# Attention start-up reordered: context item first, cached-key transpose moved earlier, PSUM waits per bank, and an earlier expert weight load

A Trainium2 kernel in raw Bass, reviewed for correctness before it was run.

## The reference

~~~python
import math
import jax, jax.numpy as jnp
from jax import lax
import numpy as np
D_MODEL = 1024
BATCH = 1
SEQ = 128
DEPTH = 1
DEC_BATCH = 1
DEC_SEQ = 512
PAST_LEN = 128
GRID_W = 64
N_HEADS = 8
QK_DIM = 64
V_DIM = 2 * QK_DIM
QK_COLS = N_HEADS * 2 * QK_DIM
V_COLS = N_HEADS * V_DIM
AXIS_DIM = QK_DIM // 2
ROPE_BASE = 10000.0
CONV_W = D_MODEL
CONV_K = 3
N_GROUPS = 4
EXPERTS_PER_GROUP = 4
N_EXPERTS = N_GROUPS * EXPERTS_PER_GROUP
TOP_K = 2
D_EXPERT = 512
Q_BLOCK = 128
IN_COLS = 3 * CONV_W + 2 * QK_COLS + V_COLS + 2 * D_MODEL
EPS = 1e-6
kernel_name = "hybrid_diffusion_conv_diffattn_hmoe_step"
def rms_norm(x, g):
    xf = x.astype(jnp.float32)
    xf = xf * lax.rsqrt(jnp.mean(xf * xf, axis=-1, keepdims=True) + EPS)
    return xf.astype(x.dtype) * g
def short_conv3(u, w):
    up = jnp.pad(u, ((0, 0), (1, 1), (0, 0)))
    return w[0] * up[:, :-2] + w[1] * up[:, 1:-1] + w[2] * up[:, 2:]
def axial_rope(x):
    n_tok = x.shape[1]
    rows = n_tok // GRID_W
    pos_row = jnp.repeat(jnp.arange(rows, dtype=jnp.float32), GRID_W)
    pos_col = jnp.tile(jnp.arange(GRID_W, dtype=jnp.float32), rows)
    inv_freq = 1.0 / (ROPE_BASE ** (jnp.arange(0, AXIS_DIM, 2, dtype=jnp.float32) / AXIS_DIM))
    half = AXIS_DIM // 2
    def rot(xa, pos):
        ang = pos[:, None] * inv_freq[None, :]
        cos = jnp.cos(ang)[None, :, None, None, :].astype(xa.dtype)
        sin = jnp.sin(ang)[None, :, None, None, :].astype(xa.dtype)
        x1, x2 = xa[..., :half], xa[..., half:]
        return jnp.concatenate([x1 * cos - x2 * sin, x1 * sin + x2 * cos], axis=-1)
    return jnp.concatenate([rot(x[..., :AXIS_DIM], pos_row), rot(x[..., AXIS_DIM:], pos_col)], axis=-1)
def diff_attention(q, k, v, lam):
    b, lq = q.shape[0], q.shape[1]
    nblk = lq // Q_BLOCK
    scale = 1.0 / math.sqrt(QK_DIM)
    qb = q.reshape(b, nblk, Q_BLOCK, N_HEADS, 2, QK_DIM).transpose(1, 0, 2, 3, 4, 5)
    def one_block(qblk):
        s = jnp.einsum('bqhcd,bkhcd->bchqk', qblk, k).astype(jnp.float32) * scale
        p = jax.nn.softmax(s, axis=-1)
        a = p[:, 0] - lam * p[:, 1]
        return jnp.einsum('bhqk,bkhv->bqhv', a.astype(v.dtype), v)
    o = lax.map(one_block, qb)
    return o.transpose(1, 0, 2, 3, 4).reshape(b, lq, N_HEADS, V_DIM)
def hier_moe(h, w_grp, b_grp, w_exp, b_exp, w1, w3, w2):
    shp = h.shape
    t = h.reshape(-1, shp[-1])
    g_logit = (t @ w_grp + b_grp).astype(jnp.float32)
    g_prob = jax.nn.softmax(g_logit, axis=-1)
    _, g_idx = lax.top_k(g_logit, 1)
    g_p = jnp.take_along_axis(g_prob, g_idx, axis=-1)
    e_logit = (t @ w_exp + b_exp).astype(jnp.float32).reshape(-1, N_GROUPS, EXPERTS_PER_GROUP)
    e_sel = jnp.take_along_axis(e_logit, g_idx[:, :, None], axis=1)[:, 0]
    top_v, top_i = lax.top_k(e_sel, TOP_K)
    w_top = jax.nn.softmax(top_v, axis=-1) * g_p
    expert_id = g_idx * EXPERTS_PER_GROUP + top_i
    combine = jnp.sum(jax.nn.one_hot(expert_id, N_EXPERTS, dtype=jnp.float32) * w_top[..., None], axis=1)
    combine = combine.astype(t.dtype)
    y = jnp.zeros_like(t)
    for e in range(N_EXPERTS):
        he = jax.nn.silu(t @ w1[e]) * (t @ w3[e])
        y = y + combine[:, e:e + 1] * (he @ w2[e])
    return y.reshape(shp)
def layer_forward(x, mod, is_latent, ctx_k, ctx_v, lam, lam_init,
                  norm1_g, w_in, conv_w, w_conv_out, q_norm_g, k_norm_g, subln_g,
                  w_attn_out, w_o, norm2_g, w_grp, b_grp, w_exp, b_exp, w1, w3, w2):
    b, l = x.shape[0], x.shape[1]
    shift1, scale1, gate1, shift2, scale2, gate2 = jnp.split(mod, 6, axis=-1)
    h = rms_norm(x, norm1_g) * (1 + scale1) + shift1
    z = h @ w_in
    sizes = [CONV_W, CONV_W, CONV_W, QK_COLS, QK_COLS, V_COLS, D_MODEL]
    idx = list(np.cumsum(sizes))
    cb, cc, cx, q, k, v, gc, ga = jnp.split(z, idx, axis=-1)
    y_conv = (cb * short_conv3(cc * cx, conv_w)) @ w_conv_out
    q = rms_norm(q.reshape(b, l, N_HEADS, 2, QK_DIM), q_norm_g)
    k = rms_norm(k.reshape(b, l, N_HEADS, 2, QK_DIM), k_norm_g)
    v = v.reshape(b, l, N_HEADS, V_DIM)
    if is_latent:
        q = axial_rope(q)
        k_lat = axial_rope(k)
        k_all = jnp.concatenate([k_lat, ctx_k], axis=1)
        v_all = jnp.concatenate([v, ctx_v], axis=1)
    else:
        k_all, v_all = k, v
    o = diff_attention(q, k_all, v_all, lam)
    o = rms_norm(o, subln_g) * (1.0 - lam_init)
    y_attn = o.reshape(b, l, V_COLS) @ w_attn_out
    mixed = jax.nn.sigmoid(gc) * y_conv + jax.nn.sigmoid(ga) * y_attn
    x = x + gate1 * (mixed @ w_o)
    h2 = rms_norm(x, norm2_g) * (1 + scale2) + shift2
    x = x + gate2 * hier_moe(h2, w_grp, b_grp, w_exp, b_exp, w1, w3, w2)
    return x, k, v
def setup_inputs(seed: int = 0) -> dict:
    key = jax.random.key(seed)
    ks = jax.random.split(key, 32)
    f32 = jnp.float32
    def nrm(k, shape, scale=1.0):
        return jax.random.normal(k, shape, f32) * scale
    d = D_MODEL
    return {
        "x_prompt": nrm(ks[0], (BATCH, SEQ, d)),
        "x_sample": nrm(ks[1], (DEC_BATCH, DEC_SEQ, d)),
        "cache_k": nrm(ks[2], (DEC_BATCH, DEPTH, PAST_LEN, N_HEADS, 2, QK_DIM)),
        "cache_v": nrm(ks[3], (DEC_BATCH, DEPTH, PAST_LEN, N_HEADS, V_DIM)),
        "c": nrm(ks[4], (DEC_BATCH, d)),
        "c_ctx": nrm(ks[5], (d,)),
        "w_ada": nrm(ks[6], (DEPTH, d, 6 * d), d ** -0.5),
        "b_ada": nrm(ks[7], (DEPTH, 6 * d), 0.02),
        "norm1_g": 1.0 + nrm(ks[8], (DEPTH, d), 0.02),
        "w_in": nrm(ks[9], (DEPTH, d, IN_COLS), d ** -0.5),
        "conv_w": nrm(ks[10], (DEPTH, CONV_K, CONV_W), CONV_K ** -0.5),
        "w_conv_out": nrm(ks[11], (DEPTH, CONV_W, d), CONV_W ** -0.5),
        "q_norm_g": 1.0 + nrm(ks[12], (DEPTH, QK_DIM), 0.02),
        "k_norm_g": 1.0 + nrm(ks[13], (DEPTH, QK_DIM), 0.02),
        "lambda_q1": nrm(ks[14], (DEPTH, QK_DIM), 0.1),
        "lambda_k1": nrm(ks[15], (DEPTH, QK_DIM), 0.1),
        "lambda_q2": nrm(ks[16], (DEPTH, QK_DIM), 0.1),
        "lambda_k2": nrm(ks[17], (DEPTH, QK_DIM), 0.1),
        "subln_g": 1.0 + nrm(ks[18], (DEPTH, V_DIM), 0.02),
        "w_attn_out": nrm(ks[19], (DEPTH, V_COLS, d), V_COLS ** -0.5),
        "w_o": nrm(ks[20], (DEPTH, d, d), d ** -0.5),
        "norm2_g": 1.0 + nrm(ks[21], (DEPTH, d), 0.02),
        "w_grp": nrm(ks[22], (DEPTH, d, N_GROUPS), d ** -0.5),
        "b_grp": nrm(ks[23], (DEPTH, N_GROUPS), 0.01),
        "w_exp": nrm(ks[24], (DEPTH, d, N_EXPERTS), d ** -0.5),
        "b_exp": nrm(ks[25], (DEPTH, N_EXPERTS), 0.01),
        "w1": nrm(ks[26], (DEPTH, N_EXPERTS, d, D_EXPERT), d ** -0.5),
        "w3": nrm(ks[27], (DEPTH, N_EXPERTS, d, D_EXPERT), d ** -0.5),
        "w2": nrm(ks[28], (DEPTH, N_EXPERTS, D_EXPERT, d), D_EXPERT ** -0.5),
    }
def reference(x_prompt, x_sample, cache_k, cache_v, c, c_ctx,
              w_ada, b_ada, norm1_g, w_in, conv_w, w_conv_out, q_norm_g, k_norm_g,
              lambda_q1, lambda_k1, lambda_q2, lambda_k2, subln_g, w_attn_out, w_o,
              norm2_g, w_grp, b_grp, w_exp, b_exp, w1, w3, w2):
    xp = x_prompt
    xs = x_sample
    new_k_list = []
    new_v_list = []
    for l in range(DEPTH):
        lam_init = 0.8 - 0.6 * math.exp(-0.3 * l)
        lam = (jnp.exp(jnp.sum((lambda_q1[l] * lambda_k1[l]).astype(jnp.float32)))
               - jnp.exp(jnp.sum((lambda_q2[l] * lambda_k2[l]).astype(jnp.float32)))
               + lam_init)
        mod_ctx = (jax.nn.silu(c_ctx) @ w_ada[l] + b_ada[l])[None, None, :]
        mod_lat = (jax.nn.silu(c) @ w_ada[l] + b_ada[l])[:, None, :]
        shared = (norm1_g[l], w_in[l], conv_w[l], w_conv_out[l], q_norm_g[l], k_norm_g[l],
                  subln_g[l], w_attn_out[l], w_o[l], norm2_g[l], w_grp[l], b_grp[l],
                  w_exp[l], b_exp[l], w1[l], w3[l], w2[l])
        xp, k_ctx, v_ctx = layer_forward(xp, mod_ctx, False, None, None, lam, lam_init, *shared)
        new_k_list.append(k_ctx)
        new_v_list.append(v_ctx)
        xs, _, _ = layer_forward(xs, mod_lat, True, cache_k[:, l], cache_v[:, l], lam, lam_init, *shared)
    new_k = jnp.stack(new_k_list, axis=1)
    new_v = jnp.stack(new_v_list, axis=1)
    return (xp, xs, new_k, new_v)
_drawn_inputs = setup_inputs
def setup_inputs(seed=0):
    import zlib
    import numpy as np
    out = dict(_drawn_inputs(seed))
    spreads = {}
    factors = {'q_norm_g': 6.288,
     'k_norm_g': 2.826,
     'lambda_q1': 8.0,
     'lambda_q2': 4.457,
     'lambda_k2': 3.253,
     'subln_g': 13.319,
     'b_grp': 15.51,
     'b_exp': 14.283,
     'cache_k': 8.0,
     'cache_v': 8.0,
     'norm2_g': 3.943}
    for name, (base, spread) in spreads.items():
        noise = np.random.default_rng([zlib.crc32(name.encode()), seed]).standard_normal(out[name].shape)
        drawn = base * np.exp(spread * noise) if base else spread * noise
        out[name] = __import__('jax').numpy.asarray(drawn.astype(out[name].dtype))
    for name, factor in factors.items():
        out[name] = (out[name] * factor).astype(out[name].dtype)
    return out
~~~

## The kernel before

This version passed the check below.

Parts that the change does not touch are left out, as marked.

~~~python
import math
from contextlib import ExitStack
import numpy as np
import concourse.bass as bass
from concourse import mybir
P = 128
D = 1024
N_LAT = 512
N_CTX = 128
T = N_LAT + N_CTX
NT = T // P
CTX = NT - 1
KT = D // P
HEADS = 8
QK = 64
GROUP_HEADS = 4
GROUPS = HEADS // GROUP_HEADS
GW = GROUP_HEADS * P
KEYS = T
KCOLS = KEYS + N_CTX
EXPERTS = 16
EGROUPS = 4
PER_GROUP = EXPERTS // EGROUPS
FF = 512
SLOTS = 128
SLOT_BITS = 7
CHUNKS = T // SLOTS
CH = 4096
PAIR_ROWS = 1024
PAIRS_ALL = 2 * PAIR_ROWS
W_SLOTS = 4
ACT_TILES = 3
LANE = 64
LAST_PAIR = 5
ADA_PAIRS = [(0, 2), (1, 3), (4, 5), (6, 7), (8, 9), (10, 11)]
EPS = 1e-6
LAM_INIT = 0.8 - 0.6 * math.exp(0.0)
SM_SCALE = 1.0 / math.sqrt(QK)
BIG = 1e30
COL = {}
for _name, _n in (("b_ada", 48), ("g1", 8), ("g2", 8), ("conv", 24), ("subln", 1), ("cT", 16), ("tokid", NT)):
    COL[_name] = (sum(n for _, n in COL.values()), _n)
COLS = sum(n for _, n in COL.values())
ROW = {}
for _name, _n in (("qg", 64), ("kg", 64), ("lam", 256), ("b_route", 20), ("desc", 4), ("ebase", 16)):
    ROW[_name] = (sum(n for _, n in ROW.values()), _n)
ROWS = sum(n for _, n in ROW.values())
TIME = (0, 3, 1, 4, 2)
PAIR_TILES = ((3, 1), (4, 2))
PAIR_OFFSET = (64, 192)
V_AT = (0, 1, 2, 3, 5)
Q, K, V_ROUND = range(3)
def round_start(g, r):
    return 2 * NT * g + NT * r
def is_plain(z):
    return z < NT or z % NT == 0
FEATURES = [("cc", 0), ("cx", 0), ("cb", 0), ("cc", 1), ("cx", 1), ("cb", 1), ("gc", 0), ("gc", 1), ("cv", 0), ("cv", 1), ("ga", 0), ("ga", 1),
            ("at", 0), ("at", 1)]
FCHUNK = {name: j for j, name in enumerate(FEATURES)}
FJOBS = 2 * len(FEATURES)
PRODUCTS = ("p1", "p6", "p7", "p5", "p2", "p3", "p4")
BANKS = 6
HALF = T // 2
def product_done(q, name):
    return len(PRODUCTS) * q + PRODUCTS.index(name) + 1
def chunk_done(j):
    return product_done(2 * j + 1, PRODUCTS[-1])
def product_bank(q, name):
    return (product_done(q, name) - 1) % BANKS
def oT_step(q, step):
    j = len(PRODUCTS) * (q - 2 * FCHUNK[("cc", 1)]) + step
    return j if 0 <= j < 2 * NT else None
CTX_AT = 8
ITEMS = GROUP_HEADS * (NT - 1) + 1
def item(n):
    m = n % ITEMS
    return None if m == CTX_AT else divmod(m - (m > CTX_AT), NT - 1)
def long_items(n):
    return n - n // ITEMS - (n % ITEMS > CTX_AT)
def psum_jobs():
    def xT(k):
        return ("xT", k, "dve" if k % 2 == 0 else "act")
    def T(z):
        return [("qkT", z, "act")]
    def products(m, a, *inside):
        jobs = []
        for name in PRODUCTS:
            jobs.append(("prod", (m, a, name), "act" if name == "p1" else "dve"))
            for after, more in inside:
                if after == name:
                    jobs += more
        return jobs
    jobs = [("ada", 0, "act"), xT(1), ("adaT", 0, "dve"), xT(0), xT(3), ("ada", 1, "act"), xT(2), ("adaT", 1, "dve")]
    jobs += [xT(k) for k in (5, 4, 7, 6)]
    for g in range(GROUPS):
        z = round_start(g, Q)
        if g == 0:
            for zz in range(NT):
                jobs.append(("qk", zz, "dve"))
                if zz:
                    jobs += T(zz - 1)
            jobs.append(("ada", 2, "act"))
        else:
            jobs += [("qk", z, "dve")] + products(3, 0, ("p3", T(z))) + products(3, 1, ("p2", T(z + 1)))
        z = round_start(g, K)
        jobs.append(("qk", z, "dve"))
        if g == 0:
            jobs += T(z - 1) + [("adaT", 2, "dve")] + products(1, 0, ("p3", T(z))) + [("ada", 3, "act")]
            jobs += products(1, 1, ("p7", [("adaT", 3, "dve")]), ("p2", T(z + 1)))
        else:
            jobs += T(z - 3) + products(4, 0, ("p1", T(z - 2)), ("p5", T(z - 1)), ("p3", T(z)))
            jobs += products(4, 1, ("p2", T(z + 1)))
        jobs += [("vA", g, "act")] + T(z + 2)
        if g == 0:
            jobs.append(("ada", 4, "act"))
        jobs += products(3 * g + 2, 0, ("p1", T(z + 3)), ("p7", [("adaT", 4, "dve")] if g == 0 else []), ("p5", T(z + 4)))
        jobs.append(("kcT", g, "act"))
    for j in range(2 * NT):
        if j:
            jobs.append(("x2T", j - 1, "act"))
        if j >= 4 and j % 2 == 0:
            jobs.append(("rank", (j - 4) // 2, "dve"))
        jobs.append(("wo", j, "dve"))
        if j >= 2 and j % 2 == 0:
            jobs.append(("route", (j - 2) // 2, "dve"))
    last = NT - 1
    jobs += [("rank", last - 1, "dve"), ("x2T", 2 * last + 1, "act"), ("route", last, "dve"), ("rank", last, "dve")]
    return jobs + [("count", 0, "dve")]
JOBS = psum_jobs()
INDEX = {(kind, n): j for j, (kind, n, _) in enumerate(JOBS)}
EMPTIED = []
_count = {"dve": 0, "act": 0}
for _, _, _who in JOBS:
    _count[_who] += 1
    EMPTIED.append((_who, _count[_who]))
def job_bank(j):
    if j < INDEX[("qk", 0)]:
        return 2 * (j % 4)
    if j < INDEX[("wo", 0)]:
        return (j - INDEX[("qk", 0)]) % 8
    return 2 * ((j - INDEX[("wo", 0)]) % 4)
def banks_of(j):
    return {job_bank(j), job_bank(j) + 1} if j < INDEX[("qk", 0)] else {job_bank(j)}
FREED_BY = [sorted({max(i for i in range(j) if bank in banks_of(i)) for bank in banks_of(j) if any(bank in banks_of(i) for i in range(j))})
            for j in range(len(JOBS))]
PAIRS = 4
ORDER = [PER_GROUP * (k % EGROUPS) + k // EGROUPS for k in range(EXPERTS)]
XG = 4
def build(nc, io):
    f32, i32, u32 = mybir.dt.float32, mybir.dt.int32, mybir.dt.uint32
    ALU, ACT, AX = mybir.AluOpType, mybir.ActivationFunctionType, mybir.AxisListType.X
    mult, add, sub = ALU.mult, ALU.add, ALU.subtract
    with ExitStack() as ctx:
        def sb(name, cols, dt=f32, rows=P):
            return ctx.enter_context(nc.sbuf_tensor(name, [rows, cols], dt))
        def sem(name):
            return ctx.enter_context(nc.semaphore(name))
# ... lines 158 to 163 left out
        ident = sb("ident", P)
        ones = sb("ones", P)
        tri = sb("tri", P)
        silu_c = sb("silu_c", 16)
# ... lines 168 to 187 left out
        idxc = sb("slot_now", 4, u32)
        unused = sb("unused", 3)
        smc = sb("context_softmax_stats", 32)
        comb = sb("pair_weights", 2 * NT)
# ... lines 192 to 194 left out
        psum = ctx.enter_context(nc.psum_tensor("psum", [P, 4096], f32))
        def psum_at(off):
            return psum[:, off:off + 512]
        Z = 10240
# ... lines 199 to 227 left out
        u2, u3 = at(Z + 16640, HALF), at(Z + 16960, HALF)
        p1, c22 = ropeC[:, 0:HALF], ropeS[:, 0:HALF]
        gate1 = at(Z + 10240, 2048).rearrange("p (v n) -> p v n", v=2)
        t_wo = at(Z + 16256, 512)
# ... lines 232 to 303 left out
        s_ws, s_kept = sem("qkv_weight_sums_made"), sem("tile_rows_kept")
        s_vprod, s_vp1, s_vread = sem("value_product_done"), sem("value_first_copied"), sem("value_product_read")
        s_lastTp, s_lastT = sem("last_probs_transposed"), sem("last_probsT_copied")
        s_aTp, s_aT, s_pv, s_o = sem("probs_transposed"), sem("probsT_copied"), sem("pv_done"), sem("o_copied")
# ... lines 308 to 331 left out
        s_acc, s_put = [sem(f"rows_gathered{b}") for b in range(2)], [sem(f"rows_put_back{b}") for b in range(2)]
        s_wgu = [sem(f"gate_up_loaded{b}") for b in range(2)]
        s_wd = [sem(f"down_loaded{b}") for b in range(2)]
        s_ofx, s_ofw, s_ofy, s_ofst = sem("more_tokens_gathered"), sem("more_weights_loaded"), sem("more_rows_put"), sem("more_rows_confirmed")
        s_outx = sem("x2_stored")
        block = ctx.enter_context(nc.Block())
        def emptied(eng, j):
            who, count = EMPTIED[j]
            eng.wait_ge(s_emptied[who], count)
        def job_done(eng, kind, n):
            eng.wait_ge(s_job, INDEX[(kind, n)] + 1)
        def job_psum(kind, n):
            bank = 512 * job_bank(INDEX[(kind, n)])
            return psum[:, bank:bank + 512 * len(banks_of(INDEX[(kind, n)]))]
        def product_psum(q, name):
            bank = 512 * product_bank(q, name)
            return psum[:, bank:bank + HALF]
        def v_psum(name):
            bank = 3072 + 512 * (PRODUCTS.index(name) % 2)
            return psum[:, bank:bank + 256]
        def tile_tokens(block_, i):
            if i == 0:
                return block_.rearrange("p k (s t) -> p k s t", s=2)[:, :, :, 0:64]
            lo = (None, 64, 192, 384, 512)[i]
            return block_[:, :, lo:lo + P]
        def kept_count(z):
            return 4 * (z // NT - 1) + z % NT
        def kept(tile):
            return v_sb[:, V_AT[tile], :]
        def more_chunks(eng, body):
            eng.wait_ge(s_meta, 1)
            total = eng.value_load(meta[0:1, 32:33], min_val=0, max_val=EXPERTS * CHUNKS)
            with eng.If(total > 0):
                with eng.Fori(0, EXPERTS) as e:
                    count = eng.value_load(meta[0:1, bass.ds(e, 1)], min_val=0, max_val=T)
                    base = eng.value_load(meta[0:1, bass.ds(e + 16, 1)], min_val=0, max_val=EXPERTS * CHUNKS)
                    with eng.Fori(1, CHUNKS) as c:
# ... lines 369 to 371 left out
        def _(sp):
# ... lines 373 to 407 left out
            load_pair(4)
            job_done(sp, "prod", (1, 1, "p4"))
            load_round(1, Q)
            sp.wait_ge(s_vprod, len(PRODUCTS))
            load_round(1, K)
            job_done(sp, "prod", (3, 1, "p4"))
            load_round(1, V_ROUND)
            def mod_row(dst, r):
                return sp.dma_start(dst, rows_dram[8 * r:8 * (r + 1), :].rearrange("a b -> (a b)").unsqueeze(0).to_broadcast([P, D]))
            def load_feature(j):
# ... lines 418 to 420 left out
                if j == 0:
                    job_done(sp, "prod", (4, 1, "p4"))
                elif j == 1:
                    sp.wait_ge(s_vprod, len(PRODUCTS) * GROUPS)
                else:
                    sp.wait_ge(s_fp, chunk_done(j - 2))
# ... lines 427 to 444 left out
                mod_row(gate1[:, v, :], v).then_inc(s_g1rows, 16)
            sp.wait_ge(s_fp, chunk_done(FCHUNK[("at", 1)]))
            for lane, n in enumerate(ADA_PAIRS[LAST_PAIR]):
                sp.dma_start(late_slot[lane], chunk_src(("ada", n))).then_inc(s_latew, 16)
            def load_gate_up(e, b):
                for j, w in enumerate((io["w1"], io["w3"])):
                    sp.dma_start(gu_slot[2 * b + j].rearrange("p (k n) -> p k n", k=KT), up_src(w, e)).then_inc(s_wgu[b], 16)
            def load_down(e, b):
                sp.dma_start(down[b].rearrange("p (k n) -> p k n", k=4), down_src(e)).then_inc(s_wd[b], 16)
            for i in range(NT - 1):
                sp.wait_ge(s_x2, 2 * i + 2)
                sp.dma_start(io["y_sample"][P * i:P * (i + 1), :], x_sb[:, D * i:D * (i + 1)]).then_inc(s_outx, 16)
                sp.wait_ge(s_h2, i + 1)
                sp.dma_start(h2_dram[P * i:P * (i + 1), :], h2[:, i, :]).then_inc(s_h2out, 16)
            job_done(sp, "wo", 2 * NT - 1)
            load_gate_up(ORDER[0], 0)
            sp.wait_ge(s_h2, NT)
            sp.dma_start(h2_dram[P * CTX:P * NT, :], h2[:, CTX, :]).then_inc(s_h2out, 16)
            sp.wait_ge(s_xg[0], 16)
            sp.dma_start(io["y_prompt"], x_sb[:, D * CTX:D * NT]).then_inc(s_outx, 16)
            sp.wait_ge(s_late, 1)
            load_gate_up(ORDER[1], 1)
            load_down(ORDER[0], 0)
            emptied(sp, INDEX[("wo", 2 * NT - 1)])
            load_down(ORDER[1], 1)
            sp.wait_ge(s_h2out, 16 * NT)
            for k in range(1, EXPERTS):
                if k + 1 < EXPERTS:
                    sp.wait_ge(s_gu, k)
                    load_gate_up(ORDER[k + 1], (k + 1) % 2)
                if 2 <= k:
                    sp.wait_ge(s_d, 2 * k - 2)
                    load_down(ORDER[k], k % 2)
            def more(e, c, k):
                sp.wait_ge(s_d, k * 2 + 2 * EXPERTS)
                for j, w in enumerate((io["w1"], io["w3"])):
                    sp.dma_start(gu_slot[j].rearrange("p (k n) -> p k n", k=KT), up_src(w, e)).then_inc(s_ofw, 16)
                sp.dma_start(down[0].rearrange("p (k n) -> p k n", k=4), down_src(e)).then_inc(s_ofw, 16)
            more_chunks(sp, more)
            job = sp.value_load(meta[0:1, 32:33], min_val=0, max_val=EXPERTS * CHUNKS)
            sp.wait_ge(s_outx, 16 * NT)
# ... lines 486 to 493 left out
        def _(pool):
            steps = [0]
            def link(ins):
                steps[0] += 1
                ins.then_inc(s_pool, 1)
                pool.wait_ge(s_pool, steps[0])
            nc.gpsimd.memset(ones[:, :], 1.0).then_inc(s_const, 1)
            link(nc.gpsimd.memset(ident[:, :], 0.0))
            nc.gpsimd.affine_select(out=ident[:, :], in_=ident[:, :], compare_op=ALU.not_equal, fill=1.0, base=0,
# ... lines 503 to 518 left out
            def rope(z):
# ... lines 520 to 523 left out
                if zz == 0:
                    if g == 0:
                        job_done(pool, "ada", 1)
                    else:
                        emptied(pool, INDEX[("kcT", g - 1)])
                        pool.wait_ge(s_pv, ITEMS * g)
                    pool.dma_start(kc, io["cache_k"][:, GW * g:GW * (g + 1)]).then_inc(s_kc[g], 16)
# ... lines 531 to 551 left out
            for g in range(GROUPS):
                for r in (Q, K):
                    m = 3 * g + r + 1
                    for part in range(NT):
                        rope(round_start(g, r) + part)
                        if part < 4:
                            if part == 0 and m == 4:
                                pool.wait_ge(s_vprod, len(PRODUCTS))
                            if part == 0 and m == 5:
                                job_done(pool, "prod", (3, 1, "p4"))
                            round_sum(m, part)
                if g == 0:
                    job_done(pool, "prod", (1, 1, "p4"))
                    for step in range(4):
                        round_sum(3, step)
            for j in range(len(FEATURES)):
                if j == 0:
                    job_done(pool, "prod", (4, 1, "p4"))
                elif j == 1:
                    pool.wait_ge(s_vprod, len(PRODUCTS) * GROUPS)
                    pool.wait_ge(s_fp, product_done(0, "p1"))
                else:
                    pool.wait_ge(s_fp, chunk_done(j - 2))
                pool.wait_ge(s_fw[j % 2], 16 * (j // 2 + 1))
                for step in range(4):
                    weight_sum(raw_slot[j % 2], sum_slot[j % 2], step, s_fs, 4 * j)
            def gather(b, index, signal):
                nc.gpsimd.indirect_dma_start(xg[b], None, h2_dram, bass.IndirectOffsetOnAxis(ap=index, axis=0)).then_inc(signal, 16)
            def take_rows(b, lat, ctx_, signal):
                nc.gpsimd.indirect_dma_start(acc_lat[b], None, io["y_sample"], bass.IndirectOffsetOnAxis(ap=lat, axis=0),
# ... lines 582 to 641 left out
        def _(act):
            A = nc.scalar.activation
# ... lines 644 to 657 left out
            act.wait_ge(s_cols, 16)
            A(silu_c[:, :], col("cT"), ACT.Silu).then_inc(s_silu, 1)
            act.wait_ge(s_silu, 1)
            act.wait_ge(s_lanes, 1)
# ... lines 662 to 703 left out
            def first_copy(m, a):
                if (m, a) == (3, 0):
                    act.wait_ge(s_vread, 6)
                elif (m, a) != (1, 0):
                    emptied(act, INDEX[("prod", (m, 0, "p4") if a else (m - 1, 1, "p4"))])
                evict("prod", (m, a, "p1"), first_p, job_psum("prod", (m, a, "p1"))[:, 0:256])
            for g in range(GROUPS):
# ... lines 711 to 752 left out
                qkT_copy(z + 4)
                evict("kcT", g, kT[:, :, N_LAT:KEYS], job_psum("kcT", g)[:, 0:GW].rearrange("p (h t) -> p h t", h=GROUP_HEADS))
                def probs_T(n):
                    act.wait_ge(s_aTp, n + 1)
# ... lines 757 to 762 left out
                def exps(n, fifth):
# ... lines 764 to 766 left out
                    S = psum[:, 1536 * (n % 2):1536 * (n % 2 + 1)]
# ... lines 768 to 784 left out
                exps(start, False)
                emptied(act, INDEX[("prod", (3 * g + 2, 0, "p4"))])
                act.wait_ge(s_vprod, len(PRODUCTS) * g + 1)
                A(first_p, v_psum("p1"), ACT.Copy).then_inc(s_vp1, 1)
                exps(start + 1, False)
                exps(start + 2, False)
                act.wait_ge(s_vread, 6 * g + 5)
                act.dma_start(io["new_v"][:, GW * g:GW * (g + 1)], v_sb[:, 5, :]).then_inc(s_nv, 16)
                for m in range(2, ITEMS + 2):
# ... lines 794 to 814 left out
            def feature_job(q):
                kind, c = FEATURES[q // 2]
                n0 = 4 * c + q % 2
                act.wait_ge(s_fp, product_done(q, "p1"))
                if q:
                    act.wait_ge(s_fuse, q)
                A(p1, product_psum(q, "p1"), ACT.Copy).then_inc(s_fc, 1)
                oT_copies(q, range(0, 7))
                if kind in ("gc", "ga"):
# ... lines 824 to 847 left out
            A(g_exp, g_less, ACT.Exp)
            A(e_exp, e_less, ACT.Exp).then_inc(s_rexp, 1)
            def tokens_T(k):
                act.wait_ge(s_T, k + 1)
                A(xgT.rearrange("p k s -> p (k s)"), psum[:, 0:1024], ACT.Copy).then_inc(s_xgT, 1)
            def gate(k):
                act.wait_ge(s_gu, k + 1)
                A(sg, psum[:, 1024:1536], ACT.Silu).then_inc(s_sg, 1)
            def hidden_T(k):
                act.wait_ge(s_HT, k + 1)
                A(hhT.rearrange("p k s -> p (k s)"), psum[:, 2048:2560], ACT.Copy).then_inc(s_hhT, 1)
            act.wait_ge(s_late, 1)
            A(late_rows, late_psum, ACT.Copy).then_inc(s_late_rows, 1)
            tokens_T(0)
            act.wait_ge(s_late_packT, 1)
            A(late_rowsT, late_rows_psum[0:16, 0:P], ACT.Copy).then_inc(s_late_copied, 1)
            act.wait_ge(s_late_copied, 1)
            act.dma_start(rows_dram[48:64, :], late_rowsT).then_inc(s_late_out, 16)
            act.wait_ge(s_late_out, 16)
            for v in range(2):
                act.dma_start(gate2[:, v, :], rows_dram[48 + 8 * v:56 + 8 * v, :].rearrange("a b -> (a b)").unsqueeze(0)
                              .to_broadcast([P, D])).then_inc(s_g2rows, 16)
            gate(0)
            tokens_T(1)
            hidden_T(0)
            with act.Fori(1, EXPERTS - 1) as e:
                gate(e)
                tokens_T(e + 1)
                hidden_T(e)
            gate(EXPERTS - 1)
            hidden_T(EXPERTS - 1)
            def more(e, c, k):
                tokens_T(k + EXPERTS)
                gate(k + EXPERTS)
                hidden_T(k + EXPERTS)
            more_chunks(act, more)
        @block.vector
        def _(dve):
            V = nc.vector
# ... lines 887 to 903 left out
            def ada_copy(p):
                job_done(dve, "adaT", p)
                made = job_psum("adaT", p)[:, 0:512].rearrange("p (t l v) -> p l t v", t=4, v=2)
                for lane, n in enumerate(ADA_PAIRS[p]):
                    last = V.tensor_tensor(mod[:, 8 * n:8 * n + 8].rearrange("p (n v) -> p n v", v=2), made[:, LANE // 2 * lane],
                                           col("b_ada")[:, 4 * n:4 * n + 4].unsqueeze(2).to_broadcast([P, 4, 2]), add)
                last.then_inc(s_emptied["dve"], 1)
            def first_scale(p):
                ada_copy(p)
                emptied(dve, INDEX[("adaT", p)])
                V.scalar_tensor_tensor(out=a1[:, 8 * p:8 * p + 8].rearrange("p (k v) -> p k v", v=2),
                                       in0=mod[:, 16 + 8 * p:24 + 8 * p].rearrange("p (k v) -> p k v", v=2), scalar=1.0,
# ... lines 916 to 936 left out
            C = ropet[:, 0:256].rearrange("p (i d) -> p i d", i=4)
            S = ropet[:, 256:512].rearrange("p (i x a f) -> p i x a f", i=4, x=2, a=2)
# ... lines 939 to 951 left out
            def qk_norm(z):
# ... lines 953 to 966 left out
                if is_plain(z):
                    ins.then_inc(s_emptied["dve"], 1)
                    emptied(dve, INDEX[("qk", z)])
                else:
                    link(ins)
# ... lines 972 to 984 left out
            def read_product(m, a, name, out, value):
                job_done(dve, "prod", (m, a, name))
                V.tensor_tensor(out, job_psum("prod", (m, a, name))[:, 0:256], value, add).then_inc(s_emptied["dve"], 1)
                emptied(dve, INDEX[("prod", (m, a, name))])
            def products_start(m, a):
# ... lines 990 to 1006 left out
            def value_read(g, name, out, value, last=True):
                dve.wait_ge(s_vprod, len(PRODUCTS) * g + PRODUCTS.index(name) + 1)
                ins = V.tensor_tensor(out, v_psum(name), value, add)
                if last:
                    ins.then_inc(s_vread, 1)
                    dve.wait_ge(s_vread, 6 * g + ("p6", "p7", "p5", "p2", "p3", "p4").index(name) + 1)
            for g in range(GROUPS):
                z = round_start(g, Q)
# ... lines 1015 to 1153 left out
            def feature_job(q, between):
# ... lines 1155 to 1169 left out
                dve.wait_ge(s_fc, q + 1)
                read("p6", u2, p1).then_inc(s_fev, 1)
                between(0)
                dve.wait_ge(s_fev, 6 * q + 1)
                read("p7", u3, u2).then_inc(s_fev, 1)
                between(1)
                dve.wait_ge(s_fev, 6 * q + 2)
                read("p5", block(n1, HALF, T, c22), u3)
                read("p5", u2, u2).then_inc(s_fev, 1)
                dve.wait_ge(s_fev, 6 * q + 3)
                if factor is not None:
# ... lines 1181 to 1184 left out
                if factor is not None:
                    times(n0, 0, 0, HALF, p1).then_inc(s_fuse, 1)
                else:
                    dve.sem_inc(s_fuse, 1)
                read("p3", block(n0, HALF, T, u2), u2).then_inc(s_fev, 1)
                dve.wait_ge(s_fev, 6 * q + 5)
                if factor is not None:
                    ins = times(n0, 0, HALF, T, u2)
                if kind == "at":
                    link(ins)
                    V.tensor_tensor(mixT[:, n0, :], mixT[:, n0, :], merged[:, n0, :], add)
                    V.tensor_tensor(mixT[:, n1, HALF:T], mixT[:, n1, HALF:T], merged[:, n1, HALF:T], add)
                read("p4", block(n1, 0, HALF, u3), u3).then_inc(s_fev, 1)
                dve.wait_ge(s_fev, 6 * q + 6)
                if factor is not None:
# ... lines 1200 to 1435 left out
        def _(pe):
# ... lines 1437 to 1452 left out
            def ada_T(p):
                ps = open_job("adaT", p)
                emptied(pe, INDEX[("ada", p)])
                for t in range(4):
                    last = tr(ps[:, P * t:P * (t + 1)], ada_rows[p % 2][:, P * t:P * (t + 1)], ident[:, :])
# ... lines 1458 to 1482 left out
            def tok_job(kind, n, m, i):
                ps = open_job(kind, n)
                pe.wait_ge(s_raw[m % 2], 16 * (m // 2 + 1))
                for k in range(KT):
                    if (kind, n) == ("qk", 0):
                        emptied(pe, INDEX[("xT", k)])
                    w = raw_slot[m % 2][:, k, :]
                    if i == 0:
# ... lines 1491 to 1496 left out
            def product_mm(ps, m, a, name):
# ... lines 1498 to 1502 left out
                def token_sum(s):
                    return th[:, s, :, off:off + P]
                x_, w_ = {"p1": (tokens(0, 0), block(0, 0)), "p6": (token_sum(1), made[:, 1]), "p7": (token_sum(2), made[:, 2]),
                          "p5": (token_sum(0), made[:, 0]), "p2": (tokens(1, 0), block(0, 1)), "p3": (tokens(1, 1), made[:, 3]),
                          "p4": (token_sum(3), block(1, 1))}[name]
                for k in range(4):
                    last = mm(ps[:, 0:256], x_[:, k, :], w_[:, k, :], start=(k == 0), stop=(k == 3))
                return last
            def product(m, a, *names):
                pe.wait_ge(s_th, 4)
                pe.wait_ge(s_ws, 4 * m)
                for name in names:
                    product_mm(open_job("prod", (m, a, name)), m, a, name).then_inc(s_job, 1)
            def qk_T(z):
                ps = open_job("qkT", z)
# ... lines 1518 to 1521 left out
            for g in range(GROUPS):
# ... lines 1523 to 1529 left out
                else:
                    tok_job("qk", z, 3, 0)
                    product(3, 0, "p1", "p6", "p7", "p5", "p2", "p3")
                    qk_T(z)
                    product(3, 0, "p4")
                    product(3, 1, "p1", "p6", "p7", "p5", "p2")
                    qk_T(z + 1)
                    product(3, 1, "p3", "p4")
                z = round_start(g, K)
                m = 3 * g + 1
                tok_job("qk", z, m, 0)
                if g == 0:
                    qk_T(z - 1)
                    ada_T(2)
                    product(m, 0, "p1", "p6", "p7", "p5", "p2", "p3")
                else:
                    qk_T(z - 3)
                    product(m, 0, "p1")
                    qk_T(z - 2)
                    product(m, 0, "p6", "p7", "p5")
                    qk_T(z - 1)
                    product(m, 0, "p2", "p3")
                qk_T(z)
                product(m, 0, "p4")
                if g == 0:
                    ada(3)
                product(m, 1, "p1", "p6", "p7")
                if g == 0:
                    ada_T(3)
                product(m, 1, "p5", "p2")
                qk_T(z + 1)
                product(m, 1, "p3", "p4")
                tok_job("vA", g, m + 1, 0)
                qk_T(z + 2)
                if g == 0:
                    ada(4)
                product(m + 1, 0, "p1")
                qk_T(z + 3)
                product(m + 1, 0, "p6", "p7")
                if g == 0:
                    ada_T(4)
                product(m + 1, 0, "p5")
                qk_T(z + 4)
                product(m + 1, 0, "p2", "p3", "p4")
                ps = open_job("kcT", g)
                pe.wait_ge(s_kc[g], 16)
                for h in range(GROUP_HEADS):
                    last = tr(ps[:, P * h:P * (h + 1)], kc[:, P * h:P * (h + 1)], ident[:, :])
                last.then_inc(s_job, 1)
                for n in range(8):
                    emptied(pe, INDEX[("kcT", g)] - n)
                def scores(n):
                    if n >= 2:
                        pe.wait_ge(s_exp, n - 1)
                    base = 1536 * (n % 2)
                    if item(n) is None:
                        for h in range(GROUP_HEADS):
                            for c in range(2):
                                half = slice(64 * c, 64 * (c + 1))
                                lo = base + GW * c + P * h
                                last = mm(psum[:, lo:lo + P], qT[half, h, P * CTX:P * NT], kT[half, h, KEYS:KEYS + N_CTX], start=True, stop=True)
                        last.then_inc(s_scores, 1)
                        return
                    h, i = item(n)
                    parts = ((0, 512, 640, 512), (1, 384, 640, 384), (0, 0, 512, 0), (1, 0, 384, 0))
                    for j, (c, lo, hi, key) in enumerate(parts):
                        if j == 3:
                            pe.wait_ge(s_tail, long_items(n + 1))
                        q = qT[64 * c:64 * (c + 1), h, P * i:P * (i + 1)]
                        last = mm(psum[:, base + KEYS * c + lo:base + KEYS * c + hi], q,
                                  kT[64 * c:64 * (c + 1), h, key:key + hi - lo], start=True, stop=True)
                        if j == 0:
                            last.then_inc(s_tail, 1)
                    last.then_inc(s_scores, 1)
                def value_product(name):
                    order = PRODUCTS.index(name)
                    if order == 2:
                        pe.wait_ge(s_vp1, g + 1)
                    elif order > 2:
                        pe.wait_ge(s_vread, 6 * g + order - 2)
                    product_mm(v_psum(name), 3 * g + 2, 1, name).then_inc(s_vprod, 1)
                start = ITEMS * g
                scores(start)
                scores(start + 1)
                value_product("p1")
                value_product("p6")
                value_product("p7")
                scores(start + 2)
                value_product("p5")
                value_product("p2")
                value_product("p3")
                value_product("p4")
                pe.wait_ge(s_vread, 6 * g + 6)
                pe.wait_ge(s_vc[g], 16)
                for m in range(ITEMS):
                    n = start + m
                    pe.wait_ge(s_mix, n + 1)
                    for j in range(4):
                        last = tr(psum[:, 3072 + P * j:3072 + P * (j + 1)], amix[n % 2][:, P * j:P * (j + 1)], ident[:, :])
                    last.then_inc(s_aTp, 1)
                    if m + 3 < ITEMS:
                        scores(n + 3)
                    pe.wait_ge(s_aT, n + 1)
                    if item(n) is not None:
                        tr(psum[:, 3072:3200], amix[n % 2][:, P * 4:P * 5], ident[:, :]).then_inc(s_lastTp, 1)
                    if m >= 1:
                        pe.wait_ge(s_o, n)
                    if item(n) is None:
                        for h in range(GROUP_HEADS):
                            last = mm(psum[:, 3584 + P * h:3712 + P * h], aT[n % 2][:, P * h:P * (h + 1)], v_sb[:, 5, P * h:P * (h + 1)],
                                      start=True, stop=True)
                    else:
                        h = item(n)[0]
                        for j in range(NT):
                            if j == 4:
                                pe.wait_ge(s_lastT, long_items(n + 1))
                            last = mm(psum[:, 3840:3968], aT[n % 2][:, P * j:P * (j + 1)], v_sb[:, j, P * h:P * (h + 1)],
                                      start=(j == 0), stop=(j == NT - 1))
                    last.then_inc(s_pv, 1)
                if g == 0:
                    pe.wait_ge(s_o, ITEMS)
            pe.wait_ge(s_rowpack, 1)
            tr(psum[0:48, 3072:3200], rowpack[:, 0:48], ident[:, :]).then_inc(s_rowsTp, 1)
            def feature_product(q, name, w, src):
                g = product_done(q, name) - 1
                if g >= BANKS:
                    q_old, order = divmod(g - BANKS, len(PRODUCTS))
                    if order == 0:
                        pe.wait_ge(s_fc, q_old + 1)
# ... lines 1659 to 1663 left out
            def feature_job(q):
# ... lines 1665 to 1684 left out
                def between(step):
                    n = oT_step(q, step)
                    if n is not None:
# ... lines 1688 to 1697 left out
                        last.then_inc(s_oTp, 1)
                operands = {"p1": (block(0, 0), tokens(0, 0)), "p6": (weight_sum(1), sums_[:, 1]), "p7": (weight_sum(2), sums_[:, 2]),
                            "p5": (weight_sum(0), sums_[:, 0]), "p2": (block(0, 1), tokens(1, 0)), "p3": (weight_sum(3), tokens(1, 1)),
                            "p4": (block(1, 1), sums_[:, 3])}
                for step, name in enumerate(PRODUCTS):
                    feature_product(q, name, *operands[name])
                    between(step)
            for q in range(FJOBS):
                feature_job(q)
                if q == 2 * FCHUNK[("at", 0)] + 1:
                    pe.wait_ge(s_rpart, 1)
                    mm(psum[:, 3072:3112], ones[:, :], r_part, start=True, stop=True).then_inc(s_rbias, 1)
            last_job = FJOBS - 1
            pe.wait_ge(s_fev, 6 * last_job + 4)
# ... lines 1712 to 1727 left out
            def route_part(i, ps, half):
                emptied(pe, INDEX[("x2T", 2 * i + half)])
                for k in range(4 * half, 4 * half + 4):
                    last = mm(ps[:, 0:20], x2T[:, i, k, :], rw_fold[:, int(i == CTX), k, :], start=(k == 0), stop=(k == KT - 1))
# ... lines 1732 to 1736 left out
            def rank(i):
# ... lines 1738 to 1740 left out
                if i:
                    last = mm(ps[:, 0:16], ones[:, :], rt[i - 1][:, 48:64], start=False, stop=True)
                last.then_inc(s_job, 1)
            def table(i):
# ... lines 1745 to 1775 left out
            pe.wait_ge(s_rexp_in, 1)
            mm(ps[:, 0:16], ones[:, :], rt[NT - 1][:, 48:64], start=True, stop=True).then_inc(s_job, 1)
            ada_part(LAST_PAIR, late_psum, range(6, 8), late_slot).then_inc(s_late, 1)
            emptied(pe, INDEX[("count", 0)])
# ... lines 1780 to 1864 left out
def kernel(**inputs):
# ... lines 1866 to 1886 left out
    io = {name: nc.dram_tensor("in_" + name, a.shape, f32, kind="ExternalInput").ap() for name, a in arrays.items()}
    outs = {"y_prompt": (N_CTX, D), "y_sample": (N_LAT, D), "new_k": (P, D), "new_v": (P, D)}
    for name, shape in outs.items():
        io[name] = nc.dram_tensor(name, shape, f32, kind="ExternalOutput").ap()
    for name, shape, dt in (("rows_scratch", (64, P), f32), ("h2_scratch", (T, D), f32), ("y_scratch", (PAIRS_ALL, D), f32),
                            ("table_scratch", (SLOTS, EXPERTS * CHUNKS), u32)):
        io[name] = nc.dram_tensor(name, shape, dt, kind="Internal").ap()
# ... lines 1894 to 1898 left out
~~~

## The change

The change shortens the gap between the QKV products and the attention of each head group. The context item becomes the first item of a group (`CTX_AT = 0`). The cached-key transpose is placed between `p2` and `p3`, so its copy overlaps the last two products. One wait for all eight PSUM banks becomes waits on only the banks that the next matmuls write, and the value products swap banks so that the transposes can start before the last value read. Late in the kernel, the first expert's down weights load sooner and the Silu table is brought in while a DMA is in flight.

~~~diff
--- before.py
+++ after.py
@@ -69,9 +69,9 @@
     return (product_done(q, name) - 1) % BANKS
 def oT_step(q, step):
     j = len(PRODUCTS) * (q - 2 * FCHUNK[("cc", 1)]) + step
     return j if 0 <= j < 2 * NT else None
-CTX_AT = 8
+CTX_AT = 0
 ITEMS = GROUP_HEADS * (NT - 1) + 1
 def item(n):
     m = n % ITEMS
     return None if m == CTX_AT else divmod(m - (m > CTX_AT), NT - 1)
@@ -112,10 +112,10 @@
             jobs += products(4, 1, ("p2", T(z + 1)))
         jobs += [("vA", g, "act")] + T(z + 2)
         if g == 0:
             jobs.append(("ada", 4, "act"))
-        jobs += products(3 * g + 2, 0, ("p1", T(z + 3)), ("p7", [("adaT", 4, "dve")] if g == 0 else []), ("p5", T(z + 4)))
-        jobs.append(("kcT", g, "act"))
+        jobs += products(3 * g + 2, 0, ("p1", T(z + 3)), ("p7", [("adaT", 4, "dve")] if g == 0 else []), ("p5", T(z + 4)),
+                         ("p2", [("kcT", g, "act")]))
     for j in range(2 * NT):
         if j:
             jobs.append(("x2T", j - 1, "act"))
         if j >= 4 and j % 2 == 0:
@@ -346,9 +346,9 @@
         def product_psum(q, name):
             bank = 512 * product_bank(q, name)
             return psum[:, bank:bank + HALF]
         def v_psum(name):
-            bank = 3072 + 512 * (PRODUCTS.index(name) % 2)
+            bank = 3072 + 512 * ((PRODUCTS.index(name) + 1) % 2)
             return psum[:, bank:bank + 256]
         def tile_tokens(block_, i):
             if i == 0:
                 return block_.rearrange("p k (s t) -> p k s t", s=2)[:, :, :, 0:64]
@@ -459,13 +459,13 @@
             job_done(sp, "wo", 2 * NT - 1)
             load_gate_up(ORDER[0], 0)
             sp.wait_ge(s_h2, NT)
             sp.dma_start(h2_dram[P * CTX:P * NT, :], h2[:, CTX, :]).then_inc(s_h2out, 16)
+            load_down(ORDER[0], 0)
             sp.wait_ge(s_xg[0], 16)
             sp.dma_start(io["y_prompt"], x_sb[:, D * CTX:D * NT]).then_inc(s_outx, 16)
             sp.wait_ge(s_late, 1)
             load_gate_up(ORDER[1], 1)
-            load_down(ORDER[0], 0)
             emptied(sp, INDEX[("wo", 2 * NT - 1)])
             load_down(ORDER[1], 1)
             sp.wait_ge(s_h2out, 16 * NT)
             for k in range(1, EXPERTS):
@@ -862,8 +862,9 @@
             act.wait_ge(s_late_packT, 1)
             A(late_rowsT, late_rows_psum[0:16, 0:P], ACT.Copy).then_inc(s_late_copied, 1)
             act.wait_ge(s_late_copied, 1)
             act.dma_start(rows_dram[48:64, :], late_rowsT).then_inc(s_late_out, 16)
+            A(unused[:, 2:3], ones[:, 0:1], ACT.Silu)
             act.wait_ge(s_late_out, 16)
             for v in range(2):
                 act.dma_start(gate2[:, v, :], rows_dram[48 + 8 * v:56 + 8 * v, :].rearrange("a b -> (a b)").unsqueeze(0)
                               .to_broadcast([P, D])).then_inc(s_g2rows, 16)
@@ -1569,16 +1570,20 @@
                 if g == 0:
                     ada_T(4)
                 product(m + 1, 0, "p5")
                 qk_T(z + 4)
-                product(m + 1, 0, "p2", "p3", "p4")
+                product(m + 1, 0, "p2")
                 ps = open_job("kcT", g)
                 pe.wait_ge(s_kc[g], 16)
                 for h in range(GROUP_HEADS):
                     last = tr(ps[:, P * h:P * (h + 1)], kc[:, P * h:P * (h + 1)], ident[:, :])
                 last.then_inc(s_job, 1)
-                for n in range(8):
-                    emptied(pe, INDEX[("kcT", g)] - n)
+                product(m + 1, 0, "p3", "p4")
+                def bank_emptied(*banks):
+                    final = INDEX[("prod", (m + 1, 0, "p4"))]
+                    for j in range(final - 7, final + 1):
+                        if job_bank(j) in banks:
+                            emptied(pe, j)
                 def scores(n):
                     if n >= 2:
                         pe.wait_ge(s_exp, n - 1)
                     base = 1536 * (n % 2)
@@ -1608,19 +1613,23 @@
                     elif order > 2:
                         pe.wait_ge(s_vread, 6 * g + order - 2)
                     product_mm(v_psum(name), 3 * g + 2, 1, name).then_inc(s_vprod, 1)
                 start = ITEMS * g
+                emptied(pe, INDEX[("kcT", g)])
+                bank_emptied(0, 1, 2)
                 scores(start)
+                bank_emptied(3, 4, 5)
                 scores(start + 1)
+                bank_emptied(6, 7)
                 value_product("p1")
                 value_product("p6")
                 value_product("p7")
                 scores(start + 2)
                 value_product("p5")
                 value_product("p2")
                 value_product("p3")
                 value_product("p4")
-                pe.wait_ge(s_vread, 6 * g + 6)
+                pe.wait_ge(s_vread, 6 * g + 5)
                 pe.wait_ge(s_vc[g], 16)
                 for m in range(ITEMS):
                     n = start + m
                     pe.wait_ge(s_mix, n + 1)
@@ -1633,8 +1642,10 @@
                     if item(n) is not None:
                         tr(psum[:, 3072:3200], amix[n % 2][:, P * 4:P * 5], ident[:, :]).then_inc(s_lastTp, 1)
                     if m >= 1:
                         pe.wait_ge(s_o, n)
+                    else:
+                        pe.wait_ge(s_vread, 6 * g + 6)
                     if item(n) is None:
                         for h in range(GROUP_HEADS):
                             last = mm(psum[:, 3584 + P * h:3712 + P * h], aT[n % 2][:, P * h:P * (h + 1)], v_sb[:, 5, P * h:P * (h + 1)],
                                       start=True, stop=True)
~~~

## The check

The check is the build for the chip, then a run in the instruction-level simulator with its race detector on. The run must end, and the outputs must be finite and agree with the reference within bounds. The ways it can end:

A. it passes
B. a data race: two accesses to the same memory (SBUF, PSUM or DRAM) that nothing orders, a PSUM bank conflict among them
C. a semaphore race: a wait that different increments can meet, or an increment or clear that is not ordered with a wait and can change what the wait sees
D. deadlock or hang: instructions wait on each other for ever, whether the build finds the cycle, the simulator stops, or the run times out
E. NaN or inf turns up in an output or on the way
F. wrong values: finite, but they differ from the reference by more than the check allows
G. a read of memory that was never written or still holds another tile's data, or an access out of bounds
H. the build refuses the kernel: no space, an operand or instruction that the hardware rules do not allow, or a check of the builder such as low-precision accumulation
I. the chip stops the program with an error

## The review, before the run

**Job order.** `psum_jobs` and the PE program both place `kcT` after `p2` and before `p3`, `p4`. ACT still evicts T(z+3), T(z+4), `kcT`, and DVE still reads p6, p7, p5, p2, p3, p4. The `EMPTIED` counts therefore match on both engines. `s_kc[g]` comes from a Pool DMA issued at the start of a round, so no cycle appears.

**Item arithmetic.** `ITEMS` is 17. With `CTX_AT = 0`, `item(0)` is None, `item(1)` is (0,0) and `item(16)` is (3,3). `long_items(1)` is 0, `long_items(2)` is 1, `long_items(18)` is 16 and `long_items(19)` is 17. The waits on `s_tail` and `s_lastT` agree with these values.

**Value products.** The swapped parity puts p1, p7, p2, p4 in bank 7 and p6, p5, p3 in bank 6. p7 waits `s_vp1`, and each later product waits for the read two products earlier, which is the same bank. Transposes go to bank 6 after `s_vread >= 6g+5`, when p3 has been read. The first PV write to bank 7 waits `6g+6`, which also covers the context rows of `v_sb`. This is safe.

**Operands of the first scores.** `emptied(pe, INDEX[("kcT", g)])` covers every earlier ACT copy, so `qT` and `kT` are complete.

**Score banks, group 0.** Counted from `qk 0`, `p4` of (2,0) is job 44. The last eight jobs are p7 in bank 5, adaT in 6, p5 in 7, T9 in 0, p2 in 1, kcT in 2, p3 in 3 and p4 in 4. `scores(0)` has base 0 and its context form writes banks 0 and 1. `bank_emptied(0, 1, 2)` covers it. `scores(1)` has base 1536 and follows `bank_emptied(3, 4, 5)`. This is safe.

**Score banks, group 1.** `start = ITEMS * g` is 17, which is odd. `base = 1536 * (n % 2)` therefore gives 1536 for the first item, so `scores(17)` writes banks 3 and 4, yet the wait ahead of it is still `bank_emptied(0, 1, 2)`.

Group 1 runs from job 45 to job 93. Its last eight jobs are p6 in bank 6, p7 in 7, p5 in 0, T19 in 1, p2 in 2, kcT in 3, p3 in 4 and p4 in 5. Before `scores(17)`, PE waits for kcT, p5, T19 and p2. The DVE count it has seen ends at p2. Nothing waits for p3.

`read_product(5, 0, "p3", ...)` reads psum columns 2048 to 2303. The context scores with c = 1 write `base + GW*c + P*h`, which is 2048 to 2175 for h = 0 and 2176 to 2303 for h = 1. These are the same bytes.

No other edge orders them. `open_job` for p4 waits only for the previous user of bank 5, job 85. `s_exp >= 16` concerns group 0. The wait that does cover p3, `bank_emptied(3, 4, 5)`, comes after `scores(17)`. The old loop over all eight jobs hid the parity.

In time, DVE probably finishes p3 while PE streams p4, so the values might survive. The ordering is still missing, and the Trainium skill's "PSUM — Partial Sum Buffer" page makes a same-bank overlap of PE and VectorE a hardware error.

**Less certain places.** `load_down(ORDER[0], 0)` now precedes `s_xg[0]` and `s_late`. Whether `down[0]` shares bytes with anything still live is in omitted lines. Whether `exps(0)` is still ordered after the p3 and p4 reads of (2,0) is in omitted lines too, and matters only if its buffers alias theirs. The extra Silu writes an unused column from `ones`, and the Copy results do not depend on it.

**Least trust:** the fixed bank lists around `scores(start)` when `start` is odd.

A 14%, B 77%, C 2%, D 2%, E 1%, F 2%, G 1%, H 1%, I 0%.

Forecast: B.

## The result

The version failed with a data race.

~~~text
PsumBankConflict: PSUM bank conflict (core 0): DVE READ(psum) and the earlier PE WRITE(psum) both use PSUM bank 4, partitions 0-31, and nothing orders them: the earlier instruction is PE instruction #854 and engine DVE is only synchronized with PE instructions through #844. Two engines may not access one 2048-byte PSUM bank within the same 32-partition quadrant at the same time, reads included and whether or not their bytes overlap (here partitions 0-127 on PE and 0-127 on DVE): the bank is one single-ported RAM per partition and the hardware does not arbitrate. On trn2 the NEFF runs to completion and NRT reports TRAINIUM_NC_ERROR_TYPE_PSUM_COLLISION (NRT_EXEC_COMPLETED_WITH_ERR, code 1004), a colliding read can return corrupted data and a colliding Activation or DVE write is mostly dropped; measured for every pairing of a PE write, an Activation read or write and a DVE read or write in one block, clean across quadrants and across banks. Order the two with a semaphore wait, or put them on different banks. (neuron-cc's scheduler fences such pairs, in a pass concourse does not run; Tile serializes the accesses to each PSUM bank.)
Prior Instruction I-5652 :  PE Matmult out=[dt.float32@psum_set+2304:[[4096, 128], [1, 128]]] in=[dt.float32@arena_set+1784448:[[27648, 64], [1, 128]], dt.float32@arena_set+1781504:[[27648, 64], [1, 128]]] start_tensor_calc=True stop_tensor_calc=True tile_size=(64, 128) tile_position=(64, 0) 
Current Instruction I-2566 : DVE TensorTensor wait:S[psum_job_done]>=105 out=[dt.float32@arena_set+17408:[[27648, 128], [1, 256]]] in=[dt.float32@psum_set+2048:[[4096, 128], [1, 256]], dt.float32@arena_set+9984:[[27648, 128], [1, 256]]] op=AluOpType.add  update:S[emptied_by_dve]++1
~~~

## The repair

A later version passed the same check. Against the failing version:

~~~diff
--- before.py
+++ after.py
@@ -1609,21 +1609,21 @@
                 def value_product(name):
                     order = PRODUCTS.index(name)
                     if order == 2:
                         pe.wait_ge(s_vp1, g + 1)
                     elif order > 2:
                         pe.wait_ge(s_vread, 6 * g + order - 2)
                     product_mm(v_psum(name), 3 * g + 2, 1, name).then_inc(s_vprod, 1)
                 start = ITEMS * g
                 emptied(pe, INDEX[("kcT", g)])
-                bank_emptied(0, 1, 2)
+                bank_emptied(*range(3 * (start % 2), 3 * (start % 2) + 3))
                 scores(start)
-                bank_emptied(3, 4, 5)
+                bank_emptied(*range(3 - 3 * (start % 2), 6 - 3 * (start % 2)))
                 scores(start + 1)
                 bank_emptied(6, 7)
                 value_product("p1")
                 value_product("p6")
                 value_product("p7")
                 scores(start + 2)
                 value_product("p5")
                 value_product("p2")
                 value_product("p3")
~~~

## Why

**Which lines.** The failing version replaces a wait on all eight banks with waits on chosen banks. It keeps the choice fixed for both head groups:

`bank_emptied(0, 1, 2)` / `scores(start)` / `bank_emptied(3, 4, 5)` / `scores(start + 1)`

But `scores(n)` picks its banks by `base = 1536 * (n % 2)`, and `start = ITEMS * g` with `ITEMS` = 17. For g = 0 the start is 0 and the first item uses banks 0 and 1. For g = 1 the start is 17, the base is 1536, and the context form writes columns 1536 to 2559, which are banks 3 and 4. The two lists are then the wrong way round.

**Which job is hit.** Twelve jobs precede `("qk", 0)`. Counted from there, group 1's last ten jobs are 84 to 93: p1, T, p6, p7, p5, T, p2, kcT, p3, p4. Job 92 is `p3` of (5, 0), in bank 92 % 8 = 4. Its index in `JOBS` is 104, so `job_done` waits for 105. The message shows exactly that: `wait:S[psum_job_done]>=105`, reading `psum_set+2048`, 256 columns.

**What PE had waited for.** Before `scores(17)`, `emptied(pe, INDEX[("kcT", g)])` gives the ACT count through kcT (bank 3). `bank_emptied(0, 1, 2)` adds p5, T and p2. The highest DVE count awaited is the one for p2. `p3` is emptied one DVE step later, and the wait that covers it stands after `scores(17)`. `s_exp` in `scores` counts the softmax steps of earlier items and says nothing of `p3`.

**The reported write.** `psum_set+2304` is 1536 + 512·1 + 128·2, the c = 1, h = 2 matmul of the context item; its operands come from partition 64, as c = 1 requires. Counting matmuls only, if the last one of `p3` is #844, `p4` takes #845 to #848. The eight context matmuls then begin at #849, and the sixth, c = 1 with h = 2, is #854. Both numbers of the message fit. This write does not touch the 256 columns DVE reads; it shares their bank. The c = 1 writes for h = 0 and h = 1 do cover those columns.

**The repair.** `bank_emptied(*range(3 * (start % 2), 3 * (start % 2) + 3))` waits for banks 3, 4 and 5 before `scores(17)`. Those are kcT, p3 and p4. The second line gives banks 0, 1 and 2 before `scores(18)`. For g = 0 the ranges are the same lists as before. PE now makes the bank 4 writes of `scores(17)` only after DVE has raised `s_emptied` for `p3`, so this is a real ordering and not a silenced check. It also waits for `p4` in bank 5, which the context form does not write.

**What has nothing to do with it.** The repair touches only those two lines, and the result passed. So the swapped `v_psum` parity, the split `s_vread` wait, the new place of `kcT`, the earlier `load_down` and the extra Silu stand as they were. `CTX_AT = 0` is not needed for the fault: a long item at base 1536 would write banks 3 to 5 and meet the same missing wait (arithmetic, not run). The earlier version was covered by `for n in range(8)`, which waited on every bank whatever the parity.

**Not settled.** Whether the overlap would have changed an output is not shown, because the detector stopped the run first. The message lists the PE write as the earlier access; if that is simulated time, the h = 0 and h = 1 writes had already replaced what DVE was about to read.

## On a chip

Yes, it can do harm: no semaphore orders the two accesses there either, so depending on timing PE may write bank 4 while DVE reads it, or replace part or all of `p3` before it is read. The Trainium skill's "PSUM — Partial Sum Buffer" page states that an overlap of two engines in one bank and quadrant is not arbitrated, raises `PSUM_COLLISION` with status 1004, and mostly corrupts colliding reads. That the bytes can be replaced outright follows from the code's column arithmetic.

## The review in hindsight

The review named the cause and the right letter. The deciding step was to evaluate the second trip with numbers: "`start = ITEMS * g` is 17, which is odd", then to place `p3` of (5, 0) in bank 4 and list what PE had waited for. Its bank number and columns for `p3` match the message, its statement that the DVE count ends at p2 follows from the code, and the repair bears out its pointer to the fixed bank lists.

One sentence lacks support: "DVE probably finishes p3 while PE streams p4". Nothing in the code shown fixes that timing, and the message lists the PE write as the earlier of the two. The review rested its case on shared bytes for h = 0 and h = 1; the reported pair is h = 2, where only the bank is shared. Those shared bytes are unordered too, and the review also cited the bank rule, so the conclusion held. Its lesser doubts about `load_down` and `exps(0)` were cleared, as far as the check sees, by the repaired version, which leaves both alone.

## What to carry to other kernels

When one wait on everything is split into waits on particular banks, derive the bank list from the same expression that picks the bank, and evaluate it on every trip. An odd number of items per trip flips a two-way buffer indexed by a running count at the start of the next trip, so a list that is right for the first trip can be exactly wrong for the second. For two engines on PSUM, compare banks and quadrants rather than bytes: disjoint columns of one bank still conflict within a quadrant.
